# A change to a kernel

A Trainium2 kernel in raw Bass. Each change is traced through the code before it is run; then its result is given, and at the end why.

## The inputs

From the reference program:

~~~python
D_MODEL = 1024
BATCH = 1
SEQ = 512
DEPTH = 1
N_META = 16
BLOCK_Q = 128
EPS = 1e-6
NEG_INF = -1e30
SSM_WIDTH = D_MODEL // 2
SSM_GROUP = 16
SSM_GROUPS = SSM_WIDTH // SSM_GROUP
SSM_STATE = 64
DT_MIN = 1e-3
DT_MAX = 1e-1
ATT_HEADS = 4
QK_DIM = 64
V_DIM = 2 * QK_DIM
ATT_WIDTH = ATT_HEADS * V_DIM
QK_COLS = ATT_HEADS * 2 * QK_DIM
IN_COLS = SSM_WIDTH + 2 * QK_COLS + ATT_WIDTH + 2 * D_MODEL
SPLITS = (SSM_WIDTH,
          SSM_WIDTH + QK_COLS,
          SSM_WIDTH + 2 * QK_COLS,
          SSM_WIDTH + 2 * QK_COLS + ATT_WIDTH,
          SSM_WIDTH + 2 * QK_COLS + ATT_WIDTH + D_MODEL)
D_FF = ((8 * D_MODEL // 3 + 127) // 128) * 128
CONV_W = 3
DEPTH_2 = 2
GLA_HEADS = 4
GLA_DK = D_MODEL // 2 // GLA_HEADS
GLA_DV = D_MODEL // GLA_HEADS
GLA_GATE_RANK = 16
GLA_TAU = 16.0
GLA_CHUNK = 64
NSA_HEADS = 16
NSA_GROUPS = 4
NSA_HPG = NSA_HEADS // NSA_GROUPS
NSA_HEAD_DIM = D_MODEL // NSA_HEADS
CMP_BLOCK = 32
CMP_STRIDE = 16
CMP_HIDDEN = 256
SLC_BLOCK = 64
def setup_inputs(seed=0):
    out = dict(first_inputs(seed))
    for name, value in second_inputs(seed + 1).items():
        if name != "x":
            out[name + "_2"] = value
    return out
def setup_inputs(seed=0):
    import zlib
    import numpy as np
    out = dict(_drawn_inputs(seed))
    spreads = {}
    factors = {'ssm_a_re': 200.0,
     'ssm_glu_b': 8.0,
     'conv_b': 3.193,
     'gla_norm_g_2': 3.464,
     'nsa_cmp_pe_2': 3.792,
     'ssm_a_im': 10.739,
     'ssm_log_dt': 2.73,
     'ssm_b_re': 11.721,
     'ssm_b_im': 19.061,
     'ssm_c_re': 11.363,
     'ssm_c_im': 14.065}
    for name, (base, spread) in spreads.items():
        noise = np.random.default_rng([zlib.crc32(name.encode()), seed]).standard_normal(out[name].shape)
        drawn = base * np.exp(spread * noise) if base else spread * noise
        out[name] = __import__('jax').numpy.asarray(drawn.astype(out[name].dtype))
    for name, factor in factors.items():
        out[name] = (out[name] * factor).astype(out[name].dtype)
    return out
~~~

## The kernel

This version passes the check below. Parts that the changes do not touch are left out, as marked.

~~~python
from contextlib import ExitStack, contextmanager
import itertools
import math
import numpy as np
import concourse.bass as bass
from concourse import mybir
F32 = mybir.dt.float32
I32 = mybir.dt.int32
U32 = mybir.dt.uint32
F32R = mybir.dt.float32r
ALU = mybir.AluOpType
ACT = mybir.ActivationFunctionType
AX = mybir.AxisListType
P = 128
D = 1024
KD = D // P
SEQ = 512
# ... lines 18 to 20 left out
TT = SEQ // P
# ... lines 22 to 36 left out
ALPHA = 4 ** 0.25
EG = 4
# ... lines 39 to 41 left out
RING = 5
NX = SEQ // P - 1
SPLITS = 5
# ... lines 45 to 98 left out
        at, out = 0, {}
# ... lines 100 to 113 left out
class Weights:
    def __init__(self, ring, landed, used):
        self.ring, self.landed, self.used = ring, landed, used
        self.parts, self.target, self.total = [], [], [0] * RING
        self.sent, self.n_used, self.free = 0, 0, {}
# ... lines 119 to 125 left out
    def slot(self, n):
        return self.ring[:, n % RING, :]
    def retire(self, n, ins):
        ins.then_inc(self.used, 1)
        self.n_used += 1
        self.free[n] = (self.used, self.n_used)
    def retired_by(self, n, sem, value):
        self.free[n] = (sem, value)
    def send(self, sp):
        while self.sent < len(self.parts) and (self.sent < RING or self.sent - RING in self.free):
            n = self.sent
            if n == self.held:
                break
            if n >= RING and self.free[n - RING]:
                sp.wait_ge(*self.free[n - RING])
            for view, src in self.parts[n]:
                sp.dma_start(view(self.slot(n)), src() if callable(src) else src).then_inc(self.landed[n % RING], 16)
            self.sent += 1
    def arrived(self, pe, n):
        pe.wait_ge(self.landed[n % RING], self.target[n])
class Split:
    def __init__(self, W, nc, homes, slabs, sizes, hi_done, lo_done, free_by):
        self.W, self.nc, self.homes, self.slabs, self.sizes = W, nc, homes, slabs, sizes
        self.hi_done, self.lo_done, self.free_by = hi_done, lo_done, free_by
    @staticmethod
    def in_turn(ws, n, read_by):
        slots = ws.shape[1]
        return [ws[:, q % slots] for q in range(n)], [None] * min(n, slots) + read_by[0:max(n - slots, 0)]
    def part(self, q, y):
        return self.homes[q][:, y, 0:self.sizes[q]].bitcast(F32R)
    def hi(self, act, q):
        self.W.arrived(act, self.slabs[q])
        if self.free_by[q]:
            act.wait_ge(*self.free_by[q])
        self.nc.scalar.copy(self.part(q, 0), self.W.slot(self.slabs[q])[:, 0:self.sizes[q]]).then_inc(self.hi_done, 1)
    def lo(self, dve, q):
        dve.wait_ge(self.hi_done, q + 1)
        self.nc.vector.tensor_tensor(self.part(q, 1), self.W.slot(self.slabs[q])[:, 0:self.sizes[q]],
                                     self.homes[q][:, 0, 0:self.sizes[q]], ALU.subtract).then_inc(self.lo_done, 1)
        self.W.retired_by(self.slabs[q], self.lo_done, q + 1)
    def both(self, pe, q, view):
        pe.wait_ge(self.lo_done, q + 1)
        return [view(self.part(q, y)) for y in range(2)]
THREE = ((0, 0), (0, 1), (1, 0))
def slab_view(k, w):
    return lambda s: s[:, 0:k * w].rearrange("p (k w) -> p k w", k=k)
# ... lines 172 to 185 left out
class Program:
    def __init__(self, nc, A, places1, places2, root):
        self.nc, self.A, self.p1, self.p2, self.root, self.stage_sems = nc, A, places1, places2, root, []
        self.offset = {}
        self.ps = root.enter_context(nc.psum_tensor("ps", [P, 8, 512], F32))
        self.ring = self.sb(root, "ring", [P, RING, 2048])
        self.ident = self.sb(root, "ident", [P, P])
# ... lines 193 to 199 left out
        self.W = Weights(self.ring, self.sems("slab_landed", *range(RING)), self.sem("slab_used"))
        self.out_stored = self.sem("out_stored")
        self.ln_in, self.squared, self.rooted, self.n_ln = self.sem("ln_in"), self.sem("ln_squared"), self.sem("ln_rooted"), 0
# ... lines 203 to 205 left out
        self.W.held = self.n_moe[0][NGRP * EG][0]
# ... lines 207 to 214 left out
        self.W.free = {n: None for n in self.W.free}
# ... lines 216 to 219 left out
    def sems(self, tag, *names):
        return [self.sem(f"{tag}_{x}") for x in names]
# ... lines 222 to 224 left out
    def over(self, name, shape, under, skip=0, dt=F32):
        return self.nc.alloc_sbuf_tensor_at(name, shape, dt, offset=self.offset[under] + skip)
# ... lines 227 to 229 left out
    def fm_slabs(self, w, c0, n, width=256):
        k = w.shape[0] // P
        return [self.W.add((slab_view(k, width), w[:, c0 + i * width:c0 + (i + 1) * width]
                            .rearrange("(k p) w -> p k w", p=P))) for i in range(n)]
# ... lines 234 to 240 left out
        units = [[None] * 3 for _ in range(NB * EG)]
        for it in range(len(units) + 2):
# ... lines 243 to 260 left out
    def weight_order(self):
        A = self.A
# ... lines 263 to 273 left out
        self.n_glow = self.fm_slabs(w, 2048, 1, 16)
        self.n_gqk = self.fm_slabs(w, 0, 4)
        self.n_gv = self.tm_slabs(w, 1024)
        self.n_gr = self.fm_slabs(w, 2064, 4)
# ... lines 278 to 287 stand in the diff
    def fm_product3(self, w, col, x, out, done, m=P):
        n = x[0].shape[1]
        for k in range(n):
            for a, b in THREE:
                ins = self.nc.tensor.matmul(out, w[a][:, k, col:col + m], x[b][:, k].bitcast(F32R),
                                            start=(k == 0 and a == b), stop=(k == n - 1 and a == 1))
        return ins.then_inc(done, 1)
# ... lines 295 to 311 left out
    def norm_stage(self, tag, gam, bet, dstT=None, dstT_lo=None, to_dram=None):
        nc, ps, W, h, st = self.nc, self.ps, self.W, self.h, self.lst
        with self.new_stage() as ctx:
            normed, turned, evac, lo_out, own = self.sems(tag, "normed", "turned", "evac", "lo_out", "own")
            def bank(t, hf):
                return ps[:, 2 * t + hf, :].rearrange("p (k c) -> p k c", k=4)
            block = ctx.enter_context(nc.Block())
            @block.scalar
            def _(act):
                for t in range(TT if dstT is not None else 0):
                    for hf in range(2):
                        act.wait_ge(turned, 2 * t + hf + 1)
                        nc.scalar.copy(dstT[:, 4 * hf:4 * hf + 4, P * t:P * (t + 1)].bitcast(F32R), bank(t, hf)).then_inc(evac, 1)
            @block.vector
            def _(dve):
                def lo_part(t):
                    for hf in range(2):
                        q, c = slice(4 * hf, 4 * hf + 4), slice(P * t, P * (t + 1))
                        dve.wait_ge(evac, 2 * t + hf + 1)
                        nc.vector.tensor_tensor(dstT_lo[:, q, c].bitcast(F32R), bank(t, hf), dstT[:, q, c], ALU.subtract).then_inc(lo_out, 1)
                link = Chain(dve, own)
                dve.wait_ge(self.rooted, 2 * self.n_ln)
                for t in range(TT):
                    if t >= 2:
                        self.centre(dve, link, gam, t)
                    nc.vector.scalar_tensor_tensor(h[:, t, :], h[:, t, :], st[:, 2, t:t + 1], bet, ALU.mult, ALU.add).then_inc(normed, 1)
                    if dstT is not None and t:
                        lo_part(t - 1)
                if dstT is not None:
                    lo_part(TT - 1)
            @block.tensor
            def _(pe):
                for t in range(TT if dstT is not None else 0):
                    pe.wait_ge(normed, t + 1)
                    for k in range(KD):
                        ins = nc.tensor.transpose(ps[:, 2 * t + k // 4, (k % 4) * P:(k % 4) * P + P], h[:, t, k * P:(k + 1) * P], self.ident[:])
                        if k % 4 == 3:
                            ins.then_inc(turned, 1)
            @block.sync
            def _(sp):
                W.send(sp)
                if to_dram is not None:
                    for t in range(TT):
                        sp.wait_ge(normed, t + 1)
                        sp.dma_start(to_dram[t * P:(t + 1) * P, :], h[:, t, :]).then_inc(self.out_stored, 16)
                    sp.wait_ge(self.out_stored, 16 * TT)
    def residual(self, link, t, new, centred, scale=ALPHA):
        st, y = self.lst, self.h[:, t, :].rearrange("p (a c) -> p a c", a=2)
        link(self.nc.vector.scalar_tensor_tensor(y, y, scale, new, ALU.mult, ALU.add, accum_out=st[:, 3, t:t + 1]))
        self.nc.vector.tensor_scalar(st[:, 4, t:t + 1], st[:, 3, t:t + 1], -1 / D, None, ALU.mult).then_inc(centred, 1)
# ... lines 362 to 372 left out
    def centre(self, dve, link, gam, t):
        x = self.h[:, t, :]
        link(self.nc.vector.scalar_tensor_tensor(x, x, self.lst[:, 4, t:t + 1], gam, ALU.add, ALU.mult))
# ... lines 376 to 380 left out
    def front_stage(self, m):
        nc, ps, W, A, h = self.nc, self.ps, self.W, self.A, self.h
        with self.new_stage() as ctx:
            sb = self.sb
            ident = self.ident
            hT, hlo, qkT, uT, v = m["hT"], m["hlo"], m["qkT"], m["uT"], m["v"]
# ... lines 387 to 948 left out
        nc, ps, W = self.nc, self.ps, self.W
        units = [(hd, i) for hd in range(H1) for i in range(TT + 1)]
# ... lines 951 to 956 left out
        halves = [range(upto[it], upto[it + 1]) for it in range(turns)]
# ... lines 958 to 1122 left out
    def mix_stage(self, m):
        nc, ps, W, A, h = self.nc, self.ps, self.W, self.A, self.h
        with self.new_stage() as ctx:
# ... lines 1126 to 1164 left out
            NU, ND = len(n_up), len(self.n_dn)
# ... lines 1166 to 1509 left out
        A, sb = self.A, self.sb
        with ExitStack() as at:
            flat = self.h[:].rearrange("p t d -> p (t d)")
            m = {"hT": x[0], "hlo": x[1], "uT": sb(at, "uT", [P, 4, T1]), "mlam": sb(at, "mlam", [P, 1]),
                 "v": flat[:, 0:2560].rearrange("p (b c) -> p b c", b=TT + 1),
                 "oT": flat[:, 2560:2560 + H1 * T1].rearrange("p (a c) -> p a c", a=H1), "qkT": sb(at, "qkT", [P, 8, T1])}
# ... lines 1516 to 1542 left out
        nc, ps, W, A, h = self.nc, self.ps, self.W, self.A, self.h
# ... lines 1544 to 1887 left out
    def moe_stage(self, tag, units, next_held, xT, yb, first, ln_loads):
        nc, ps, W, A, h = self.nc, self.ps, self.W, self.A, self.h
        with self.new_stage() as ctx:
# ... lines 1891 to 1896 left out
            gs, eq, over = (sb(ctx, f"{tag}_{n}", [P, 16]) for n in ("gs", "eq", "over"))
# ... lines 1898 to 1919 left out
            hb = sb(ctx, tag + "_hb", [P, 2, 256])
            hT = sb(ctx, tag + "_hT", [P, 2, 2, 2 * P])
            ws = sb(ctx, tag + "_ws", [P, SPLITS, 2, 2048])
            onehot = sb(ctx, tag + "_onehot", [P, TT, 2 * P])
            rh, rl = (ws[:, 3 + y].rearrange("p a (t c) -> p (a t) c", t=2) for y in range(2))
            normed, turned, evac, rs, rh_done, rl_done, hot, xp_done, xp_out, gate_done, gw_done, aown = self.sems(
                tag, "normed", "turned", "evac", "rs", "rh_done", "rl_done", "hot", "xp_done", "xp_out", "gate_done", "gw_done", "aown")
            ln_in, squared, lst, n_ln = self.ln_in, self.squared, self.lst, self.n_ln
            self.n_ln += 1
            hot_done, hot_out, yh_out, yl_out, back_done, centred = self.sems(
                tag, "hot_done", "hot_out", "yh_out", "yl_out", "back_done", "centred")
            LAST = NB - 2
# ... lines 1932 to 1938 stand in the diff
                tag, "loaded", "zeroed", "ones_set", "rows_in", "lg_done", "s_out", "g_done", "cum_done", "gid_done", "slot_done",
                "sent", "xt_done", "xt_hi", "xt_lo", "hi_done", "lo_done", "slab_read", "sg_out", "h_done", "t_done",
                "t_hi", "t_lo", "d_done", "y_out", "y_in", "h_out", "own")
            x_in, y_stored = self.sems(tag + "_x_in", 0, 1), self.sems(tag + "_y_stored", 0, 1)
# ... lines 1943 to 1946 left out
            NU = len(units)
            slabs = sorted(n for u in units for n in u)
            at = {n: q for q, n in enumerate(slabs)}
            NQ = len(slabs)
            down = [n in {u[2] for u in units} for n in slabs]
            block = ctx.enter_context(nc.Block())
            def part(q, y):
                return ws[:, q % SPLITS, y].bitcast(F32R)
            @block.tensor
            def _(pe):
# ... lines 1957 to 2007 left out
                def turn_x(blk, q):
# ... lines 2009 to 2012 left out
                    for k in range(4):
# ... lines 2014 to 2019 stand in the diff
                        if e == 0 and blk >= 2:
                            pe.wait_ge(xt_lo, 2 * (blk - 2) + 2)
                        if it >= 2:
                            pe.wait_ge(h_done, it - 1)
                        for half in range(2):
                            q = at[units[it][half]]
                            pe.wait_ge(lo_done, q + 1)
# ... lines 2027 to 2044 left out
                        if it in (EG * LAST + 3, EG * LAST + 5):
# ... lines 2046 to 2048 left out
                            if n:
                                pe.wait_ge(hot_out, 1)
# ... lines 2051 to 2093 stand in the diff
                if first:
                    act.wait_ge(self.zeros_in, 16 * NB)
                def hi(q):
                    if q >= NQ:
                        return
                    W.arrived(act, slabs[q])
                    if q >= SPLITS:
                        act.wait_ge(slab_read, q - SPLITS + 1)
                    x = W.slot(slabs[q])
                    if down[q]:
                        nc.scalar.copy(part(q, 0), x).then_inc(hi_done, 1)
                    else:
                        nc.scalar.copy(part(q, 0).rearrange("p (k j w) -> p j k w", k=4, j=2),
                                       x.rearrange("p (j k w) -> p j k w", k=4, j=2)).then_inc(hi_done, 1)
# ... lines 2108 to 2139 left out
                def load_x(blk):
                    if blk >= 4:
                        act.wait_ge(xt_done, 2 * (blk - 3))
                        act.wait_ge(h_done, EG * (blk - 1))
                    else:
                        act.wait_ge(sent, n_sent)
                    act.dma_start(xb[:, blk % 2, 0:D], self.x_slots[P * blk:P * (blk + 1), :]).then_inc(x_in[blk % 2], 16)
                    act.dma_start(xb[:, blk % 2, D:XROW], self.g_slots[P * blk:P * (blk + 1), :]).then_inc(x_in[blk % 2], 16)
# ... lines 2148 to 2151 left out
                def round_y(n):
                    act.wait_ge(slab_read, at[units[EG * (LAST + n + 1) - 1][2]] + 1)
# ... lines 2154 to 2159 stand in the diff
                        round_y(0)
                    if it < NU:
                        blk, e = divmod(it, EG)
# ... lines 2163 to 2165 left out
                        act.wait_ge(slab_read, at[units[it][1]] + 1)
                        if it >= 2:
                            act.wait_ge(h_done, it - 1)
                        nc.scalar.activation(sg[:, it % 2], ps[:, it % 2, 0:256], ACT.Silu).then_inc(sg_out, 1)
                        if it in (EG * LAST + 3, EG * LAST + 5):
# ... lines 2171 to 2176 stand in the diff
                        if e in (1, 2) and 2 <= blk + 1 < NB:
# ... lines 2178 to 2187 stand in the diff
                            load_x(u // EG + 2)
                    if it >= 2 and nxt < NQ and nxt - SPLITS <= at[units[it - 2][2]]:
                        hi(nxt)
# ... lines 2191 to 2198 left out
            def _(pool):
                pool.wait_ge(slot_done, 1)
                for t in range(TT):
                    nc.gpsimd.indirect_dma_start(self.x_slots, bass.IndirectOffsetOnAxis(slot[:, t:t + 1], 0),
                                                 h[:, t, :], None).then_inc(sent, 16)
                pool.wait_ge(gate_done, 1)
                for t in range(TT):
                    nc.gpsimd.indirect_dma_start(self.g_slots, bass.IndirectOffsetOnAxis(slot[:, t:t + 1], 0),
                                                 gate4[:, t, :], None).then_inc(sent, 16)
                for blk in range(LAST):
                    pool.wait_ge(y_out, blk + 1)
                    pool.dma_start(self.y_slots[P * blk:P * (blk + 1), :], yb[:, blk % 2, :]).then_inc(y_stored[blk % 2], 16)
# ... lines 2211 to 2216 stand in the diff
                for to, frm in ln_loads:
                    pool.dma_start(to, frm).then_inc(ln_in, 16)
            @block.vector
            def _(dve):
# ... lines 2221 to 2234 left out
                def lo(q):
                    if q >= NQ:
                        return
                    dve.wait_ge(hi_done, q + 1)
                    x = W.slot(slabs[q])
                    if down[q]:
                        ins = V.tensor_tensor(part(q, 1), x, ws[:, q % SPLITS, 0], ALU.subtract)
                    else:
                        o, x0 = (y.rearrange("p (k j w) -> p j k w", k=4, j=2) for y in (part(q, 1), ws[:, q % SPLITS, 0]))
                        ins = V.tensor_tensor(o, x.rearrange("p (j k w) -> p j k w", k=4, j=2), x0, ALU.subtract)
                    ins.then_inc(lo_done, 1)
                    W.retired_by(slabs[q], lo_done, q + 1)
# ... lines 2247 to 2315 left out
                V.tensor_copy(gw[:], ps[:, 4, 0:2 * EG].rearrange("p (b e) -> p b e", b=2)).then_inc(h_out, 1)
                dve.wait_ge(h_out, 1)
                def rest_y(n):
                    for hf in range(2):
                        dve.wait_ge(yh_out, 2 * n + hf + 1)
# ... lines 2321 to 2331 stand in the diff
                        if e == 0 and blk >= 2:
                            dve.wait_ge(x_in[blk % 2], 32 * (blk // 2))
                            link(V.tensor_copy(gw[:, blk % 2, :], xb[:, blk % 2, D:XROW]))
                        if it >= 2:
                            dve.wait_ge(t_done, it - 1)
                        if it in (EG * LAST, EG * LAST + 4):
                            if it > EG * LAST:
                                dve.wait_ge(hot_done, 1)
                            link(V.tensor_scalar(slotf[:], slotf[:], -float(P * (LAST if it == EG * LAST else 1)), None, ALU.add))
                            for t in range(TT):
                                V.tensor_scalar(hot_flat[:, P * t:P * (t + 1)].bitcast(F32R), slots[:, 0:P], slotf[:, t:t + 1], None,
# ... lines 2343 to 2366 stand in the diff
                        if blk >= LAST:
                            continue
                        dve.wait_ge(slab_read, at[units[u][2]] + 1)
                        if blk >= 2:
                            dve.wait_ge(y_stored[blk % 2], 16 * (blk // 2))
                        V.tensor_copy(yb[:, blk % 2, :].rearrange("p (a c) -> p a c", a=2),
                                      ps[:, 3 + 2 * (blk % 2):5 + 2 * (blk % 2), :]).then_inc(y_out, 1)
                dve.wait_ge(y_in, 16 * TT)
                for t in range(TT):
                    V.scalar_tensor_tensor(h[:, t, :], h[:, t, :], ALPHA, rows[:, t, 0:D], ALU.mult, ALU.add).then_inc(h_out, 1)
                V.memset(lst[:], 0.0).then_inc(h_out, 1)
                dve.wait_ge(h_out, TT + 2)
# ... lines 2379 to 2385 stand in the diff
                for to, frm in loads:
                    sp.dma_start(to, frm).then_inc(loaded, 16)
                W.send(sp)
                sp.wait_ge(gid_done, 1)
# ... lines 2390 to 2392 left out
    def second_block(self, out, held):
        A, sb = self.A, self.sb
        with ExitStack() as ctx:
            xT = sb(ctx, "xT", [P, KD, SEQ])
            gb = sb(ctx, "ln_gb", [P, 2, D])
# ... lines 2398 to 2418 left out
    def nsa(self, xT, gb, next_loads):
        sb = self.sb
        m = {"xT": xT, "gb": gb, "ln_loads": next_loads}
        with ExitStack() as at:
            m.update({"qT": sb(at, "nqT", [P, KD, SEQ]), "kd": sb(at, "nkd", [P, 2, NG, SEQ]),
                      "vsw": sb(at, "nvsw", [P, TT, 512]), "gates": sb(at, "ngates", [P, TT, 48]),
                      "kcT": sb(at, "nkcT", [P, NG, NCMP])})
            flat = xT[:].rearrange("p k c -> p (k c)")
# ... lines 2427 to 2433 stand in the diff
            m["cb"], m["ib"] = (sb(at, "n" + n, [P, P], mybir.dt.bfloat16) for n in ("cb", "ib"))
            m["cmask"] = sb(at, "ncmask", [P, TT, NCMP])
            self.nsa_compress(m)
# ... lines 2437 to 2448 stand in the diff
            ws = sb(ctx, "np_ws", [P, 2, 2, 2048])
            by_feature = m["vsw"][0:48, TT - 1, :]
# ... lines 2451 to 2456 stand in the diff
            flat = [(self.n_nkv[j], i, (j, i)) for j in range(2) for i in range(2)]
            rope2 = [(self.n_nkv[2 + j], i, ("k", j, i)) for j in range(2) for i in range(2)]
# ... lines 2459 to 2475 stand in the diff
                            if it - 3 - r:
                                pe.wait_ge(kc_out, it - 3 - r)
                        self.fm_product3(w, i * P, x, ps[:, it % 4, :], pr_done)
                    u = it - 1
                    if u >= 0 and tiles[u][0] == "rope":
# ... lines 2481 to 2512 stand in the diff
                        act.wait_ge(pr_done, it + 1)
                        if r >= 2:
# ... lines 2515 to 2541 stand in the diff
                        for half in range(2):
# ... lines 2543 to 2557 left out
                    V.scalar_tensor_tensor(t2[:, 0], raw[:, s], scale, cos[:], ALU.mult, ALU.mult).then_inc(cosd, 1)
# ... lines 2559 to 2563 left out
                    else:
                        for g in range(2):
                            q = slice(64 * g, 64 * g + 64)
                            ins = V.tensor_tensor(kd[q, what[1], 2 * what[2] + g, :], t2[q, 0], t2[q, 1], ALU.add)
                            if g:
# ... lines 2569 to 2575 stand in the diff
                    pool.dma_start(to, frm).then_inc(loaded, 16)
            @block.sync
            def _(sp):
                for kv in range(2):
                    sp.wait_ge(kc_out, 2 * kv + 2)
                    for half in range(2):
                        for gp in range(2):
                            for e in range(2):
# ... lines 2584 to 2588 left out
                for j in range(2):
                    for i in range(2):
                        sp.wait_ge(rope_done, 2 * j + i + 1)
                        for g in range(2):
                            a, b = slice(64 * g, 64 * g + 64), slice(64 - 64 * g, 128 - 64 * g)
                            sp.dma_start(kd[b, j, 2 * i + g, :], kd[a, j, 2 * i + g, :]).then_inc(dup, 16)
                sp.wait_ge(dup, 16 * 8)
                sp.wait_ge(paired, 16 * 32)
    def nsa_compress(self, m):
        nc, ps, W, A = self.nc, self.ps, self.W, self.A
        with self.new_stage() as ctx:
# ... lines 2600 to 2610 left out
            loaded, h_done, h_out, turned, h1_out, rep_done, k_done, k_out, sw_done, v_done, v_out, zeroed, own = self.sems(
# ... lines 2612 to 2718 left out
    def nsa_attention(self, m):
        nc, ps, W = self.nc, self.ps, self.W
        with self.new_stage() as ctx:
            sb = self.sb
            qT, kd, vsw, gates, vc, pcT, kcT = m["qT"], m["kd"], m["vsw"], m["gates"], m["vc"], m["pcT"], m["kcT"]
# ... lines 2724 to 2729 left out
            ws = sb(ctx, "na_ws", [P, 2, 2, 2048])
            st = sb(ctx, "na_st", [P, 4, 8])
            cb, ib, cmask = m["cb"], m["ib"], m["cmask"]
            s_done, maxed, exped, scaled, t_done, t_out, pv_done, o_done, hi_out, lo_out, \
                hi_done, lo_done, w_read, y_done, centred, own = self.sems(
# ... lines 2735 to 2944 left out
    arrays, A = {}, {}
# ... lines 2946 to 2950 left out
        A[name] = nc.dram_tensor(f"in_{name}", a.shape, _mybir.dt.from_np(a.dtype), kind="ExternalInput").ap()
# ... lines 2952 to 2955 left out
~~~

## The check

Each version is built for the chip and then run in the instruction-level simulator with its race detector on. The run must end, and the outputs must be finite and agree with the reference within bounds. A version can fail by a data race, a semaphore race, a deadlock, NaN or inf, wrong values, a read of memory that it has not written, or a refusal by the build. The simulator fills memory that was never written with NaN and refuses most reads of bytes that still belong to an earlier tile. The race detector takes semaphore waits and drains, with what follows from them, as order. Queue order serves between TensorE's matmuls and transposes, except in the row-tile case below; on another engine it does not order a compute instruction's write after an earlier compute instruction's read, whatever the distance. It also counts as data races, when nothing orders them, two engines on one PSUM bank and 32-partition quadrant, reads included; two matmuls from different row tiles of one tiling mode into one bank and quadrant; and two Pool instructions in which different Q7 cores both read or both write the same 16 partitions, the cores being counted from each operand's start partition. A wait on an engine's compute instruction covers its earlier compute instructions. Most reads of SBUF or PSUM bytes last written under another tensor's name are refused, padding included.

## Change 1, to the kernel above

~~~diff
--- before.py
+++ after.py
@@ -278,10 +278,10 @@
         self.n_go = self.tm_slabs(A["gla_w_out_2"][0])
         self.n_moe = [self.moe_slabs(0)]
         w = A["nsa_w_in_2"][0]
+        self.n_nv = [self.fm_slabs(w, c, 1)[0] for c in (1792, 2304)]
+        self.n_gate = self.fm_slabs(w, 2560, 1, 48)[0]
         self.n_nkv = [self.fm_slabs(w, c, 1)[0] for c in (1024, 1280, 1536, 2048)]
         self.n_nq = self.fm_slabs(w, 0, 4)
-        self.n_gate = self.fm_slabs(w, 2560, 1, 48)[0]
-        self.n_nv = [self.fm_slabs(w, c, 1)[0] for c in (1792, 2304)]
         self.n_cmp = [self.cmp_slabs(A["nsa_w_cmp_k1_2"][0]), self.cmp_slabs(A["nsa_w_cmp_v1_2"][0])]
         self.n_no = self.tm_slabs(A["nsa_w_out_2"][0])
         self.n_moe.append(self.moe_slabs(1))
@@ -1932,7 +1932,8 @@
             hot_flat = onehot[:].rearrange("p t c -> p (t c)")
             yh, yl = ([xbT[:, (LAST + n) % 2, a].rearrange("p k c -> p (k c)") for n in range(2)] for a in range(2))
             turned_hot = [hot_flat[:, SEQ:2 * SEQ], hot_flat[:, 0:SEQ]]
-            back = (0, 5, 3, 0)
+            def returned(t):
+                return (ps[:, 0:2], ps[:, 5:7], ps[:, 3:5], ps[:, 2:8:5])[t]
             n_sent = 16 * 2 * TT
             (loaded, zeroed, ones_set, rows_in, lg_done, s_out, g_done, cum_done, gid_done, slot_done, sent, xt_done, xt_hi, xt_lo,
              hi_done, lo_done, slab_read, sg_out, h_done, t_done, t_hi, t_lo, d_done, y_out, y_in, h_out, own) = self.sems(
@@ -2014,6 +2015,37 @@
                         x = xb[:, blk % 2, 0:D].rearrange("p (q k) -> p k q", k=KD)[:, 4 * q + k, :]
                         ins = nc.tensor.transpose(ps[:, 7, P * k:P * (k + 1)], x, self.ident[:])
                     ins.then_inc(xt_done, 1)
+                def turn_hidden(u):
+                    pe.wait_ge(h_done, u + 1)
+                    if u:
+                        pe.wait_ge(t_lo, u)
+                    for k in range(2):
+                        ins = nc.tensor.transpose(ps[:, 2, P * k:P * (k + 1)], hb[:, u % 2, P * k:P * (k + 1)], self.ident[:])
+                    ins.then_inc(t_done, 1)
+                def down_product(u):
+                    blk, e = divmod(u, EG)
+                    q = at[units[u][2]]
+                    pe.wait_ge(lo_done, q + 1)
+                    pe.wait_ge(t_lo, u + 1)
+                    if e == 0 and blk >= 2:
+                        pe.wait_ge(y_out, blk - 1)
+                    v = [slab_view(2, D)(part(q, y)) for y in range(2)]
+                    for k in range(2):
+                        for a, b in ((0, 0), (0, 1), (1, 0)):
+                            for hf in range(2):
+                                ins = nc.tensor.matmul(ps[:, 3 + 2 * (blk % 2) + hf, :],
+                                                       hT[:, u % 2, a, P * k:P * (k + 1)].bitcast(F32R),
+                                                       v[b][:, k, 512 * hf:512 * hf + 512], start=(e == 0 and k == 0 and a == b),
+                                                       stop=(e == EG - 1 and k == 1 and a == 1))
+                    ins.then_inc(slab_read, 1)
+                def bring_back(t, n, halves=(0, 1)):
+                    for hf in halves:
+                        for a in range(2):
+                            ins = nc.tensor.matmul(returned(t)[:, hf, :], turned_hot[n][:, P * t:P * (t + 1)].bitcast(F32R),
+                                                   (yh, yl)[a][n][:, 512 * hf:512 * hf + 512].bitcast(F32R),
+                                                   start=(a == n == 0), stop=(a == n == 1))
+                    if n and halves[-1]:
+                        ins.then_inc(back_done, 1)
                 for it in range(NU + 2):
                     if it < NU:
                         blk, e = divmod(it, EG)
@@ -2051,43 +2083,27 @@
                             for t in range(TT):
                                 ins = nc.tensor.transpose(ps[:, 7, P * t:P * (t + 1)], hot_flat[:, P * t:P * (t + 1)], self.ident[:])
                             ins.then_inc(hot_done, 1)
-                    u = it - 1
-                    if 0 <= u < NU:
-                        pe.wait_ge(h_done, u + 1)
-                        if u:
-                            pe.wait_ge(t_lo, u)
-                        for k in range(2):
-                            ins = nc.tensor.transpose(ps[:, 2, P * k:P * (k + 1)], hb[:, u % 2, P * k:P * (k + 1)], self.ident[:])
-                        ins.then_inc(t_done, 1)
-                    u = it - 2
-                    if u >= 0:
-                        blk, e = divmod(u, EG)
-                        q = at[units[u][2]]
-                        pe.wait_ge(lo_done, q + 1)
-                        pe.wait_ge(t_lo, u + 1)
-                        if e == 0 and blk >= 2:
-                            pe.wait_ge(y_out, blk - 1)
-                        v = [slab_view(2, D)(part(q, y)) for y in range(2)]
-                        for k in range(2):
-                            for a, b in ((0, 0), (0, 1), (1, 0)):
-                                for hf in range(2):
-                                    ins = nc.tensor.matmul(ps[:, 3 + 2 * (blk % 2) + hf, :],
-                                                           hT[:, u % 2, a, P * k:P * (k + 1)].bitcast(F32R),
-                                                           v[b][:, k, 512 * hf:512 * hf + 512], start=(e == 0 and k == 0 and a == b),
-                                                           stop=(e == EG - 1 and k == 1 and a == 1))
-                        ins.then_inc(slab_read, 1)
+                    if 1 <= it < NU:
+                        turn_hidden(it - 1)
+                    if it >= 2:
+                        down_product(it - 2)
+                    if it == NU:
+                        turn_hidden(NU - 1)
+                        pe.wait_ge(hot_out, 1)
+                        pe.wait_ge(yl_out, 2)
+                        bring_back(1, 0)
+                pe.wait_ge(h_done, NU)
+                bring_back(0, 0)
+                pe.wait_ge(t_lo, NU)
                 pe.wait_ge(hot_out, 2)
-                pe.wait_ge(yl_out, 4)
-                for t in range(TT):
-                    if t == 3:
-                        pe.wait_ge(centred, 1)
-                    for hf in range(2):
-                        for n in range(2):
-                            for a in range(2):
-                                ins = nc.tensor.matmul(ps[:, back[t] + hf, :], turned_hot[n][:, P * t:P * (t + 1)].bitcast(F32R),
-                                                       (yh, yl)[a][n][:, 512 * hf:512 * hf + 512].bitcast(F32R),
-                                                       start=(a == n == 0), stop=(a == n == 1))
-                    ins.then_inc(back_done, 1)
+                bring_back(3, 0)
+                for hf in range(2):
+                    pe.wait_ge(yl_out, 3 + hf)
+                    bring_back(0, 1, (hf,))
+                bring_back(1, 1)
+                bring_back(2, 0)
+                bring_back(2, 1)
+                bring_back(3, 1)
             @block.scalar
             def _(act):
                 link = Chain(act, aown)
@@ -2154,6 +2170,11 @@
                     for hf in range(2):
                         nc.scalar.copy(yh[n][:, 512 * hf:512 * hf + 512].bitcast(F32R), ps[:, 3 + 2 * ((LAST + n) % 2) + hf, :])\
                             .then_inc(yh_out, 1)
+                def round_hidden(u):
+                    act.wait_ge(t_done, u + 1)
+                    if u >= 2:
+                        act.wait_ge(slab_read, at[units[u - 2][2]] + 1)
+                    nc.scalar.copy(hT[:, u % 2, 0].bitcast(F32R), ps[:, 2, 0:256]).then_inc(t_hi, 1)
                 nxt = SPLITS
                 for it in range(NU + 1):
                     if it == EG * (LAST + 1) + 2:
@@ -2171,6 +2192,8 @@
                             n = (it - EG * LAST - 3) // 2
                             act.wait_ge(hot_done, n + 1)
                             nc.scalar.copy(turned_hot[n].bitcast(F32R), ps[:, 7, :]).then_inc(hot_out, 1)
+                        if it == NU - 2:
+                            round_hidden(it - 1)
                         while nxt < NQ and nxt - SPLITS <= at[units[it][1]]:
                             hi(nxt)
                             nxt += 1
@@ -2178,10 +2201,8 @@
                             copy_x(blk + 1, e - 1)
                     u = it - 1
                     if u >= 0:
-                        act.wait_ge(t_done, u + 1)
-                        if u >= 2:
-                            act.wait_ge(slab_read, at[units[u - 2][2]] + 1)
-                        nc.scalar.copy(hT[:, u % 2, 0].bitcast(F32R), ps[:, 2, 0:256]).then_inc(t_hi, 1)
+                        if it != NU - 2:
+                            round_hidden(u)
                         if u in (2, 3):
                             load_x(u)
                         if u % EG == EG - 1 and 4 <= u // EG + 2 < NB:
@@ -2211,6 +2232,7 @@
                 pool.wait_ge(sent, n_sent)
                 for i in range(2):
                     pool.wait_ge(y_stored[i], 16 * ((LAST + 1 - i) // 2))
+                W.arrived(pool, units[NU - 3][2])
                 for t in range(TT):
                     nc.gpsimd.indirect_dma_start(rows[:, t, 0:D], None, self.y_slots,
                                                  bass.IndirectOffsetOnAxis(slot[:, t:t + 1], 0)).then_inc(y_in, 16)
@@ -2321,11 +2343,14 @@
                         q = slice(512 * hf, 512 * hf + 512)
                         V.tensor_tensor(yl[n][:, q].bitcast(F32R), ps[:, 3 + 2 * ((LAST + n) % 2) + hf, :], yh[n][:, q], ALU.subtract)\
                             .then_inc(yl_out, 1)
+                def rest_hidden(u):
+                    dve.wait_ge(t_hi, u + 1)
+                    V.tensor_tensor(hT[:, u % 2, 1].bitcast(F32R), ps[:, 2, 0:256], hT[:, u % 2, 0], ALU.subtract).then_inc(t_lo, 1)
                 nxt = SPLITS
                 for it in range(NU + 1):
                     if it < NU:
                         blk, e = divmod(it, EG)
-                        while nxt < NQ and nxt - SPLITS <= at[units[it][0]]:
+                        while nxt < NQ - 1 and nxt - SPLITS <= at[units[it][0]]:
                             lo(nxt)
                             nxt += 1
                         dve.wait_ge(sg_out, it + 1)
@@ -2343,24 +2368,22 @@
                                                 ALU.is_equal).then_inc(hot, 1)
                         V.scalar_tensor_tensor(hb[:, it % 2], sg[:, it % 2], gw[:, blk % 2, e:e + 1], ps[:, it % 2, 256:512],
                                                ALU.mult, ALU.mult).then_inc(h_done, 1)
-                        while nxt < NQ and nxt - SPLITS <= at[units[it][1]]:
+                        if it >= NU - 2:
+                            rest_hidden(it - 1)
+                        while nxt < NQ - 1 and nxt - SPLITS <= at[units[it][1]]:
                             lo(nxt)
                             nxt += 1
                         if e in (1, 2) and 2 <= blk + 1 < NB:
                             lo_x(blk + 1, e - 1)
-                    u = it - 1
-                    if u >= 0:
-                        dve.wait_ge(t_hi, u + 1)
-                        V.tensor_tensor(hT[:, u % 2, 1].bitcast(F32R), ps[:, 2, 0:256], hT[:, u % 2, 0], ALU.subtract).then_inc(t_lo, 1)
-                    if it >= 2 and nxt < NQ and nxt - SPLITS <= at[units[it - 2][2]]:
+                    if it == NU:
+                        lo(NQ - 1)
+                    if 1 <= it < NU - 2 or it == NU:
+                        rest_hidden(it - 1)
+                    if it >= 2 and nxt < NQ - 1 and nxt - SPLITS <= at[units[it - 2][2]]:
                         lo(nxt)
                         nxt += 1
-                    u = it - 3 if it < NU else NU - 1
-                    if u >= 0 and u % EG == EG - 1:
-                        if it == NU:
-                            while nxt < NQ:
-                                lo(nxt)
-                                nxt += 1
+                    u = it - 3
+                    if u >= 0 and u % EG == EG - 1 and it < NU:
                         blk = u // EG
                         if blk == LAST:
                             rest_y(0)
@@ -2379,7 +2402,7 @@
                 rest_y(1)
                 for t in range(TT):
                     dve.wait_ge(back_done, t + 1)
-                    self.residual(link, t, ps[:, back[t]:back[t] + 2, :], centred, 1.0)
+                    self.residual(link, t, returned(t), centred, 1.0)
                 self.centre_first(dve, link, yb[:, 0])
             @block.sync
             def _(sp):
@@ -2427,7 +2450,6 @@
             m["kpair"] = [[flat[:, 1024 * (2 * kv + 1 - q):] for q in range(2)] for kv in range(2)]
             with ExitStack() as cc:
                 m.update({"o": sb(cc, "no_o", [P, TT, D]), "xh": sb(cc, "nxh", [P, KD, SEQ]), "xl": sb(cc, "nxl", [P, KD, SEQ])})
-                self.norm_stage("l1", gb[:, 0], gb[:, 1], m["xh"], m["xl"])
                 self.nsa_project(m)
             m["vc"] = sb(at, "nvc", [P, NG, 256])
             m["pcT"] = sb(at, "npcT", [P, TT, NG, P])
@@ -2437,12 +2459,12 @@
             self.recycle_semaphores()
             self.nsa_attention(m)
     def nsa_project(self, m):
-        nc, ps, W, A = self.nc, self.ps, self.W, self.A
+        nc, ps, W, A, h = self.nc, self.ps, self.W, self.A, self.h
         with self.new_stage() as ctx:
             sb = self.sb
             x, kd = (m["xh"], m["xl"]), m["kd"]
             raw, t2 = (m["gb"][:, i].rearrange("p (a c) -> p a c", a=2) for i in range(2))
-            cos, sin = self.h[:, TT, 0:SEQ], self.h[:, TT, SEQ:2 * SEQ]
+            cos, sin = h[:, TT, 0:SEQ], h[:, TT, SEQ:2 * SEQ]
             swap = sb(ctx, "np_swap", [P, P])
             pe_ = sb(ctx, "np_pe", [P, 32])
             kc = m["o"][:].rearrange("p (a b) (c d n) -> p a b c d n", a=2, c=2, d=2)
@@ -2451,6 +2473,7 @@
             loaded, pr_done, raw_out, sw_done, rope_done, kc_out, dup, paired, own, cosd, g_done, g_out, g_turned, v_done, v_out, hi_done, lo_done = \
                 self.sems("np", "loaded", "pr_done", "raw_out", "sw_done", "rope_done", "kc_out", "dup", "paired", "own", "cos_done",
                           "g_done", "g_out", "g_turned", "v_done", "v_out", "hi_done", "lo_done")
+            normed, turned, x_hi, x_lo = self.sems("np", "normed", "turned", "x_hi", "x_lo")
             loads = [(cos, self.const(2, "cos")), (sin, self.const(2, "sin")), (swap[:], self.const(2, "swap"))]
             loads += [(pe_[64 * g:64 * g + 64, :], A["nsa_cmp_pe_2"].rearrange("o t d -> d (o t)")) for g in range(2)]
             rope = [(self.n_nq[i // 2], i % 2, ("q", i)) for i in range(8)]
@@ -2459,17 +2482,56 @@
             tiles = [("flat", *x) for x in flat] + [("rope", *x) for x in rope2] + [("rope", *x) for x in rope]
             NT = len(tiles)
             nrope = [sum(t[0] == "rope" for t in tiles[:i]) for i in range(NT + 1)]
-            homes, free_by = Split.in_turn(ws, 11, [(pr_done, 2 * i + 2) for i in range(8)] + [(g_done, 1)])
-            S = Split(W, nc, homes, self.n_nkv + self.n_nq + [self.n_gate] + self.n_nv, [2048] * 8 + [KD * 48] + [2048] * 2,
+            q_place, k_place = (self.over("np_" + n, [P, 2, 2048], n)[:] for n in ("nqT", "nkd"))
+            homes = [ws[:, 0], ws[:, 1], q_place, k_place, ws[:, 0], ws[:, 1], q_place] + [ws[:, i % 2] for i in range(4)]
+            free_by = [None, None, None, None, (v_done, TT), (v_done, TT), (g_done, 1)] + [(pr_done, n) for n in (4, 6, 10, 12)]
+            S = Split(W, nc, homes, self.n_nv + [self.n_gate] + self.n_nkv + self.n_nq, [2048] * 2 + [KD * 48] + [2048] * 8,
                       hi_done, lo_done, free_by)
+            FIRST = 3
             block = ctx.enter_context(nc.Block())
+            def turned_bank(t, hf):
+                return ps[:, 4 + 2 * (t % 2) + hf, :].rearrange("p (k c) -> p k c", k=4)
             @block.tensor
             def _(pe):
+                def turn_tile(t):
+                    pe.wait_ge(normed, t + 1)
+                    if t >= 2:
+                        pe.wait_ge(x_lo, 2 * (t - 1))
+                    for k in range(KD):
+                        ins = nc.tensor.transpose(turned_bank(t, k // 4)[:, k % 4, :], h[:, t, k * P:(k + 1) * P], self.ident[:])
+                        if k % 4 == 3:
+                            ins.then_inc(turned, 1)
+                def values(t):
+                    pe.wait_ge(x_lo, 2 * t + 2)
+                    for j in range(2):
+                        w = S.both(pe, j, slab_view(KD, 256))
+                        for k in range(KD):
+                            for a, b in THREE:
+                                ins = nc.tensor.matmul(ps[:, t, 256 * j:256 * j + 256], x[a][:, k, P * t:P * (t + 1)].bitcast(F32R),
+                                                       w[b][:, k, :], start=(k == 0 and a == b), stop=(k == KD - 1 and a == 1))
+                    ins.then_inc(v_done, 1)
+                turn_tile(0)
+                turn_tile(1)
+                values(0)
+                turn_tile(2)
+                values(1)
+                turn_tile(3)
+                values(2)
+                pe.wait_ge(x_lo, 2 * TT)
+                w = S.both(pe, 2, slab_view(KD, 48))
+                self.fm_product3(w, 0, x, ps[0:48, 4, :], g_done, m=48)
+                values(3)
+                pe.wait_ge(g_out, 1)
+                for i in range(TT):
+                    ins = nc.tensor.transpose(ps[:, 5, 48 * i:48 * i + 48], by_feature[:, P * i:P * (i + 1)], self.ident[0:48, 0:48])
+                ins.then_inc(g_turned, 1)
                 for it in range(NT + 1):
                     if it < NT:
                         kind, n, i, what = tiles[it]
-                        w = S.both(pe, it // 2, slab_view(KD, 256))
-                        if it >= 4:
+                        w = S.both(pe, FIRST + it // 2, slab_view(KD, 256))
+                        if it < 4:
+                            pe.wait_ge(v_out, it + 1)
+                        else:
                             r = nrope[it - 3]
                             if r:
                                 pe.wait_ge(raw_out, r)
@@ -2481,32 +2543,39 @@
                         r = nrope[u]
                         if r == 0:
                             pe.wait_ge(loaded, 16 * len(loads))
+                            pe.wait_ge(g_out, 2)
                         pe.wait_ge(raw_out, r + 1)
                         if r >= 2:
                             pe.wait_ge(rope_done, r - 1)
                         nc.tensor.matmul(ps[:, 4 + r % 2, :], swap[:], raw[:, r % 2], start=True, stop=True)\
                             .then_inc(sw_done, 1)
-                w = S.both(pe, 8, slab_view(KD, 48))
-                self.fm_product3(w, 0, x, ps[0:48, 6, :], g_done, m=48)
-                for t in range(TT):
-                    if t == 1:
-                        pe.wait_ge(raw_out, 12)
-                        pe.wait_ge(g_out, 1)
-                        for i in range(TT):
-                            ins = nc.tensor.transpose(ps[:, 5, 48 * i:48 * i + 48], by_feature[:, P * i:P * (i + 1)], self.ident[0:48, 0:48])
-                        ins.then_inc(g_turned, 1)
-                    for j in range(2):
-                        w = S.both(pe, 9 + j, slab_view(KD, 256))
-                        for k in range(KD):
-                            for a, b in THREE:
-                                ins = nc.tensor.matmul(ps[:, (7, 0, 1, 2)[t], 256 * j:256 * j + 256],
-                                                       x[a][:, k, P * t:P * (t + 1)].bitcast(F32R), w[b][:, k, :],
-                                                       start=(k == 0 and a == b), stop=(k == KD - 1 and a == 1))
-                    ins.then_inc(v_done, 1)
             @block.scalar
             def _(act):
+                def round_tile(t):
+                    for hf in range(2):
+                        act.wait_ge(turned, 2 * t + hf + 1)
+                        nc.scalar.copy(x[0][:, 4 * hf:4 * hf + 4, P * t:P * (t + 1)].bitcast(F32R), turned_bank(t, hf)).then_inc(x_hi, 1)
+                def value_out(t):
+                    act.wait_ge(v_done, t + 1)
+                    nc.scalar.copy(m["vsw"][:, t, :], ps[:, t, :]).then_inc(v_out, 1)
                 S.hi(act, 0)
+                round_tile(0)
                 S.hi(act, 1)
+                round_tile(1)
+                S.hi(act, 2)
+                round_tile(2)
+                value_out(0)
+                round_tile(3)
+                act.preload_act_table(ACT.Sigmoid)
+                S.hi(act, 3)
+                value_out(1)
+                value_out(2)
+                act.wait_ge(g_done, 1)
+                nc.scalar.activation(by_feature, ps[0:48, 4, :], ACT.Sigmoid).then_inc(g_out, 1)
+                act.wait_ge(g_turned, 1)
+                nc.scalar.copy(m["gates"][:].rearrange("p t c -> p (t c)"), ps[:, 5, 0:48 * TT]).then_inc(g_out, 1)
+                value_out(3)
+                S.hi(act, 4)
                 for it, (kind, n, i, what) in enumerate(tiles):
                     if kind == "rope":
                         r = nrope[it]
@@ -2515,27 +2584,40 @@
                             act.wait_ge(cosd, r - 1)
                             act.wait_ge(sw_done, r - 1)
                         nc.scalar.copy(raw[:, r % 2], ps[:, it % 4, :]).then_inc(raw_out, 1)
-                    if i:
-                        S.hi(act, it // 2 + 2)
-                S.hi(act, 10)
-                act.wait_ge(g_done, 1)
-                nc.scalar.activation(by_feature, ps[0:48, 6, :], ACT.Sigmoid).then_inc(g_out, 1)
-                for t in range(TT):
-                    if t == 1:
-                        act.wait_ge(g_turned, 1)
-                        nc.scalar.copy(m["gates"][:].rearrange("p t c -> p (t c)"), ps[:, 5, 0:48 * TT])
-                    act.wait_ge(v_done, t + 1)
-                    nc.scalar.copy(m["vsw"][:, t, :], ps[:, (7, 0, 1, 2)[t], :]).then_inc(v_out, 1)
+                    if i and it // 2 + 2 < 8:
+                        S.hi(act, FIRST + it // 2 + 2)
             @block.vector
             def _(dve):
                 link = Chain(dve, own)
                 V = nc.vector
+                def norm(t):
+                    if t >= 2:
+                        self.centre(dve, link, m["gb"][:, 0], t)
+                    V.scalar_tensor_tensor(h[:, t, :], h[:, t, :], self.lst[:, 2, t:t + 1], m["gb"][:, 1], ALU.mult, ALU.add).then_inc(normed, 1)
+                def rest_tile(t):
+                    for hf in range(2):
+                        q, c = slice(4 * hf, 4 * hf + 4), slice(P * t, P * (t + 1))
+                        dve.wait_ge(x_hi, 2 * t + hf + 1)
+                        V.tensor_tensor(x[1][:, q, c].bitcast(F32R), turned_bank(t, hf), x[0][:, q, c], ALU.subtract).then_inc(x_lo, 1)
+                dve.wait_ge(self.rooted, 2 * self.n_ln)
+                norm(0)
                 S.lo(dve, 0)
+                norm(1)
+                rest_tile(0)
                 S.lo(dve, 1)
+                norm(2)
+                rest_tile(1)
+                norm(3)
+                rest_tile(2)
+                rest_tile(3)
+                dve.wait_ge(normed, TT)
+                S.lo(dve, 2)
+                S.lo(dve, 3)
+                S.lo(dve, 4)
                 dve.wait_ge(loaded, 16 * len(loads))
                 for it, (kind, n, i, what) in enumerate(tiles):
-                    if i:
-                        S.lo(dve, it // 2 + 2)
+                    if i and it // 2 + 2 < 8:
+                        S.lo(dve, FIRST + it // 2 + 2)
                     if kind == "flat":
                         dve.wait_ge(pr_done, it + 1)
                         src = ps[:, it % 4, :].rearrange("p (n t e) -> p e n t", t=8, e=2)
@@ -2569,7 +2651,6 @@
                                 ins.then_inc(rope_done, 1)
                             else:
                                 link(ins)
-                S.lo(dve, 10)
             @block.gpsimd
             def _(pool):
                 for to, frm in loads:
~~~

### Trace

1. Hunks in order.
- `weight_order`: the slabs become nv(2), gate, nkv(4), nq(4).
- moe names: `returned(t)` replaces `back`, giving banks 0-1, 5-6, 3-4 and (2,7).
- moe PE: `turn_hidden`, `down_product` and `bring_back` are split out, and the tail is reordered (semaphores `hot_out`, `yl_out`, `t_lo`, `back_done`).
- moe ACT: `round_hidden` moves earlier at `NU - 2`.
- moe Pool: `W.arrived(pool, units[NU - 3][2])` is added.
- moe DVE: `rest_hidden` moves, and `lo(NQ - 1)` is deferred to `it == NU`.
- `nsa`: the call of `norm_stage("l1", ...)` goes.
- `nsa_project`: it takes over normalising, turning and splitting x; values and gates come first; weight homes lie over `nqT` and `nkd`; `FIRST = 3` is the slab offset.

2. moe tail, hidden path. Can `t_lo` stall it? At DVE `it = NU-3`, `1 <= it < NU - 2` gives `rest_hidden(NU-4)`, so `t_lo` = NU-3. PE `turn_hidden(NU-3)` at `it = NU-2` waits `t_lo >= NU-3`. ACT `round_hidden(NU-3)` waits `t_done >= NU-2`, which that turn gives. At `NU-1` DVE runs `rest_hidden(NU-2)` after `h_done`, and ACT runs `round_hidden(NU-2)` at the end of its trip. At `NU`, `rest_hidden(NU-1)` follows `lo(NQ - 1)`. The counts are complete and each index occurs once.

3. moe banks. `bring_back(1, 0)` writes banks 5-6 after `yl_out >= 2`, when only block LAST has been read. That is sound if LAST is odd (banks `3 + 2 * (blk % 2)` = 5). The value of `NB` stands in left-out lines, so nothing is concluded. `returned(3)` uses bank 2 after `pe.wait_ge(t_lo, NU)` and bank 7 after `hot_out >= 2`; both earlier readers are thereby covered. `returned(0)` uses banks 0-1 after `h_done >= NU`, whose product read bank 1 or 0 last; `sg_out` precedes `h_done` through DVE's wait.

4. nsa_project homes. Splits 0,1 are nv in ws0, ws1; 2 is gate in q_place; 3 is nkv0 in k_place; 4,5 are nkv1,2 in ws0, ws1; 6 is nkv3 in q_place; 7-10 are nq in ws0, ws1, ws0, ws1. Reuse: 4 and 5 wait `(v_done, TT)`, 6 waits `(g_done, 1)`, 7 waits `pr_done` 4 (tiles 2,3 read split 4), 8 waits 6, 9 waits 10, 10 waits 12. All match the last reader. Both overlays are 2*2048*4 = 16384 bytes, the size of `nqT` (8*512*4) and `nkd` (2*4*512*4).

5. Do results overwrite a weight still in use? `kd` is first written at tile 4, after `sw_done >= 1`, past product 5; split 3 was read by products 0,1. `qT` is first written at tile 8, past product 9; split 6 was read by 6,7. The waits on the swap matmul cover those earlier PE instructions.

6. PSUM in the new prologue. Turned tiles use banks 4-5 and 6-7 alternately; `turn_tile(2)` waits `x_lo >= 2`, `turn_tile(3)` waits 4. The gate product into bank 4 waits `x_lo >= 8`. Values use bank t, and product `it < 4` waits `v_out >= it+1`. ACT's value_out(3) stands after `g_turned`, which PE gives after `values(3)` and `g_out >= 1`. No circle there.

7. Who sends the slabs now? `Weights.send` issues slab n only if n < RING or `self.sent - RING in self.free`, with RING = 5. The free entry for split q is made by `W.retired_by` inside `S.lo`, so splits 5 to 10 can only be sent by a `W.send` traced within `nsa_project`. At most splits 0-4 can be sent before it: split 5 takes the slot of split 0. The moe sync block's `W.send(sp)` comes after its DVE block registered its frees, so it can supply those five even without the removed norm stage's send.

8. Where can that in-stage send stand? The ACT block and Pool block show none. The sync block begins with `for kv in range(2):` and `sp.wait_ge(kc_out, 2 * kv + 2)`; five lines below that wait, inside or after its loop, are left out. Eleven splits need more than the ring, so the send must be among those lines. Whatever its exact place, on the SP queue it comes after `kc_out >= 2`.

9. What does `kc_out >= 2` need? PE's wait `kc_out, it - 3 - r` counts one per flat tile, so it needs DVE to finish tiles 0 and 1. DVE's loop at `it = 1` has `i = 1`, and `if i and it // 2 + 2 < 8: S.lo(dve, FIRST + it // 2 + 2)` gives `S.lo(dve, 5)`, placed before `if kind == "flat"`. `lo` waits `hi_done >= 6`. ACT gives that in `S.hi(act, 5)`, called at its own `it = 1`, which first runs `self.W.arrived(act, self.slabs[5])`.

10. Has split 5 arrived? It is nkv[2], the sixth slab, in the slot of nv[0]. Its DMA follows SP's `kc_out >= 2`. DVE raised `kc_out` to 1 at tile 0 only. So SP waits for DVE, DVE for ACT, ACT for the DMA that SP has not issued. Could a different issuer help? `send` takes one engine and moves `self.sent` on; none of the other printed queues calls it, and Vector code does not issue these DMAs.

11. Why was this free of a circle before the change? `S.lo(dve, it // 2 + 2)` asked for split 2 at tile 1, split 3 at tile 3 and 4 at tile 5, all within the first five. Split 5 was asked for at tile 7, after all four `kc_out` increments. Now the shift by `FIRST = 3` asks for split 5 at tile 1 and split 6 at tile 3, while the sync order is unchanged.

12. Other places. The Pool wait on slab `units[NU - 3][2]` needs only its load, which moe's sync sends once slots are retired by DVE; `y_in` is read by DVE after its loop, so no circle through it. `normed` reaches 4 before `dve.wait_ge(normed, TT)`, on the same queue.

13. Weighing: the homes, banks and counters of the new prologue hold up. The circle in steps 8-10 is met on every schedule, since each wait is in program order on its queue. The remaining doubt is the left-out `NB`, and left-out helper lines. The forecast is that the run stops in `nsa_project` at flat tile 1 with SP, DVE and ACT waiting on each other.

Verdict before the run: it deadlocks (chance of passing: 8 in 100).

### Result

The version deadlocked.

~~~text
DeadlockException: Deadlock detected!
simulate(): machine quiescent with 17 timeline(s) still parked — deadlock:
  core 0 I-14023: parked on SemWait { wait: SyncWait { sync_type: semaphore, id: 126, ant_name: Some("np_lo_done"), wait_mode: sem_ge_imm, wait_value: Some(6), wait_reg: None }, receive_overhead_ns: 12 }
  core 0 I-14421: parked on SemWait { wait: SyncWait { sync_type: semaphore, id: 104, ant_name: Some("slab_landed_4"), wait_mode: sem_ge_imm, wait_value: Some(704), wait_reg: None }, receive_overhead_ns: 4 }
  core 0 I-14530: parked on SemWait { wait: SyncWait { sync_type: semaphore, id: 125, ant_name: Some("np_hi_done"), wait_mode: sem_ge_imm, wait_value: Some(6), wait_reg: None }, receive_overhead_ns: 7 }
[cut]
~~~

## Trying a fix

Steps 8 to 10 found this circle: `slab_landed_4` at 704 is ACT's arrival wait, `np_hi_done` 6 is DVE's `S.lo(dve, 5)`, and `np_lo_done` 6 is PE's split 5. SP's line is cut. The sends must precede SP's `kc_out` wait.

~~~diff
--- before.py
+++ after.py
@@ -2658,4 +2658,5 @@
             @block.sync
             def _(sp):
+                W.send(sp)
                 for kv in range(2):
                     sp.wait_ge(kc_out, 2 * kv + 2)
~~~

The DVE block is traced first, so all eleven frees exist and this send covers splits 5 to 10, waiting only for `np_lo_done` 1 to 6. Later slabs wait for up to 11, reached at DVE tile 11, and the printed lines up to there need nothing from SP. The copies of `kc` and `kd` start later, but only SP's closing waits are seen to count them. Left-out waits on `paired` or `dup`, or a race that the deadlock hid, remain the risk. Chance of passing: 82 in 100.

The patched version passed the check.

The run confirms the circle and that a send ahead of the `kc_out` waits opens it; the patched version was not run on a chip. "The sends must precede SP's `kc_out` wait" is stricter than the circle: split 5 must be sent before the wait at 2 and split 6 before the wait at 4, while splits 7 to 10 are asked for from tile 5 on, after all four `kc_out` increments. So the unbounded `W.send(sp)` over-orders: the `kc` copies, the first of which needed only `kc_out >= 2`, now stand behind `lo_done` waits up to 11, so none is issued before DVE reaches tile 11. The `kd` copies already came after the send that step 8 infers in the left-out lines.

## Why change 1 failed

The code decides this case: SP executes its queue in program order, so a wait ahead of a send holds back each slab that the send would issue. A consumer that must run before that wait clears may ask only for slabs already issued. Before the change, the five slabs in the ring covered the flat tiles. The circle is made of real semaphore waits, so a chip would hang too: the Trainium skill's hang guide lists unsatisfiable semaphore waits among the causes (not run).

The trace in hindsight. The forecast was right. Steps 8 to 10 decided it, and they hold. Step 8 inferred the send's place from left-out lines; the patched version, which adds a send ahead of the `kc_out` wait and passes, supports it. Step 3 left LAST's parity open; the pass shows no fault there but does not print the value. Step 7's question, whether five slabs arrive without the norm stage's send, is settled: a park at `hi_done` 6 means splits 0 to 4 were rounded. No second fault showed once the deadlock was gone.

To carry over. When slabs are reordered or a prefetch index is shifted in a ring, find for each consumer the send that issues its slab, and check that no wait ahead of that send on the issuing queue depends, directly or through other queues, on work that stands behind the consumer's wait for that slab. A wait on the consumer's earlier work, such as `lo_done` 1 for split 5, is harmless.
